# A change to a kernel

A Trainium2 kernel in raw Bass. Each change is traced through the code before it is run; then its result is given, and at the end why.

## The inputs

From the reference program:

~~~python
D_MODEL = 2048
BATCH = 1
SEQ = 256
DEPTH = 1
D_MIX = D_MODEL
MLSTM_WIDTH = D_MIX // 2
MLSTM_HEADS = 4
MLSTM_HEAD_DIM = MLSTM_WIDTH // MLSTM_HEADS
MLSTM_CHUNK = 128
CONV_WIDTH = 4
S5_WIDTH = D_MIX - MLSTM_WIDTH
S5_GROUP = 16
S5_GROUPS = S5_WIDTH // S5_GROUP
S5_STATE = 64
S5_DT_MIN = 1e-3
S5_DT_MAX = 1e-1
PEER_HEADS = 8
PEER_NKEYS = 128
PEER_EXPERTS = PEER_NKEYS * PEER_NKEYS
PEER_TOPK = 16
PEER_QDIM = 256
PEER_BLOCK = 128
RMS_EPS = 1e-6
N_IN = 4 * MLSTM_WIDTH + 2 * MLSTM_HEADS + S5_WIDTH
HEAD_DIM = 128
SB_HEADS = 6
SB_BLOCK = 128
DIL_GROUPS = ((128, 1), (512, 4), (2048, 16))
DIL_HEADS_PER_GROUP = 2
DIL_HEADS = DIL_HEADS_PER_GROUP * len(DIL_GROUPS)
GLA_HEADS = 4
GLA_DK = 128
GLA_DV = 256
GLA_GATE_RANK = 16
GLA_GATE_TAU = 16.0
GLA_CHUNK = 64
N_BRANCH = 3
D_FF = -(-8 * D_MODEL // (3 * 256)) * 256
N_MOD = 6
EPS = 1e-6
SB_W = SB_HEADS * HEAD_DIM
DIL_W = DIL_HEADS * HEAD_DIM
DIL_OUT_W = DIL_HEADS_PER_GROUP * HEAD_DIM
def setup_inputs(seed=0):
    out = dict(first_inputs(seed))
    for name, value in second_inputs(seed + 1).items():
        if name != "x":
            out[name + "_2"] = value
    return out
def setup_inputs(seed=0):
    import zlib
    import numpy as np
    out = dict(_drawn_inputs(seed))
    spreads = {}
    factors = {'s5_lambda_re': 47.088,
     'norm1_gain_2': 8.0,
     'norm2_gain_2': 8.0,
     'sb_q_gain_2': 34.215,
     'sb_k_gain_2': 30.419,
     'dil_q_gain_2': 8.0,
     'dil_k_gain_2': 8.0,
     'b_gla_a_2': 8.0,
     'gla_out_gain_2': 8.0}
    for name, (base, spread) in spreads.items():
        noise = np.random.default_rng([zlib.crc32(name.encode()), seed]).standard_normal(out[name].shape)
        drawn = base * np.exp(spread * noise) if base else spread * noise
        out[name] = __import__('jax').numpy.asarray(drawn.astype(out[name].dtype))
    for name, factor in factors.items():
        out[name] = (out[name] * factor).astype(out[name].dtype)
    return out
~~~

## The kernel

This version passes the check below. Parts that the changes do not touch are left out, as marked.

~~~python
import math
from contextlib import ExitStack
import numpy as np
import concourse.bass as bass
from concourse import mybir
from concourse.alu_op_type import AluOpType as ALU
F32 = mybir.dt.float32
F32R = mybir.dt.float32r
U32 = mybir.dt.uint32
ACT = mybir.ActivationFunctionType
AX = mybir.AxisListType.X
P = 128
NB = 512
KS = 4
SLOTS = 4
PARTS = 2
# ... lines 17 to 20 left out
def build(nc, a, out):
    T, D = a["x"].shape[1:]
    TT = T // P
    KD = D // P
    EPS = 1e-6
    W = a["mlstm_norm_g"].shape[1]
    H = a["b_gates"].shape[1] // 2
    DH = W // H
# ... lines 29 to 53 left out
    FF = a["w_ffn_out_2"].shape[1]
    NMOD = 6
    assert TT == 2 and HD == P and TC * SC == TILES and PS * 2 == P
    ctx = ExitStack()
    with ctx:
        def sb(name, shape, dt=F32):
            return ctx.enter_context(nc.sbuf_tensor(name, shape, dt))
        phase_sems = []
        def sem(name):
            phase_sems.append(nc.alloc_semaphore(name=name))
            return phase_sems[-1]
# ... lines 65 to 68 left out
        ps = [ctx.enter_context(nc.psum_tensor(f"bank{i}", [P, NB], F32)) for i in range(8)]
# ... lines 70 to 74 left out
        def place_at(name, words, dt=F32, at=None):
            if at is None:
                at = taken_at[0]
                taken_at[0] += words
            assert at + words <= ARENA, (name, at + words - ARENA)
            return nc.alloc_sbuf_tensor_at(name, [P, words], dt, offset=base + 4 * at), at
        SLAB = KS * NB
        ring_, ring_at = place_at("ring", SLOTS * SLAB)
        ring_low_, _ = place_at("ring_low", SLOTS * SLAB, F32R, ring_at)
        high_, parts_at = place_at("slab_high", PARTS * SLAB, F32R)
        low_, low_at = place_at("slab_low", PARTS * SLAB, F32R)
        parts_, _ = place_at("parts_scratch", 2 * PARTS * SLAB, F32, parts_at)
        spare, _ = place_at("slab_low_scratch", PARTS * SLAB, F32, low_at)
        res_, _ = place_at("res", TT * D)
        aTh_, aT_at = place_at("left_high", KD * T, F32R)
        aTl_, _ = place_at("left_low", KD * T, F32R)
        aTs, _ = place_at("left_scratch", 2 * KD * T, F32, aT_at)
        ident, _ = place_at("ident", P)
        ones, _ = place_at("ones", P)
        upto, _ = place_at("upto", P)
        causal, _ = place_at("causal", P)
        small, _ = place_at("small", 256)
        POOL = ARENA - taken_at[0] - TT * D
        pool, pool_at = place_at("pool", POOL)
        nat_, _ = place_at("nat", TT * D)
        def view(ap, shape):
            names = "abcd"[:len(shape)]
            return ap.rearrange(f"p ({' '.join(names)}) -> p {' '.join(names)}", **dict(zip(names, shape)))
# ... lines 103 to 106 left out
        res, nat = view(res_[:, :], [TT, D]), view(nat_[:, :], [TT, D])
        aTh, aTl = view(aTh_[:, :], [KD, T]), view(aTl_[:, :], [KD, T])
# ... lines 109 to 112 left out
            def take(self, *shape):
                n = int(np.prod(shape))
                ap = self.tensor[:, self.at:self.at + n]
                self.at += n
                assert self.at <= self.tensor.shape[1], self.at
                return view(ap, shape) if len(shape) > 1 else ap
        landed = [ctx.enter_context(nc.semaphore(f"slab_landed{i}")) for i in range(SLOTS)]
        slabs_used = ctx.enter_context(nc.semaphore("slabs_used"))
        high_done = ctx.enter_context(nc.semaphore("slab_high_parts"))
        low_done = ctx.enter_context(nc.semaphore("slab_low_parts"))
# ... lines 123 to 133 left out
        OB = D // NB
# ... lines 135 to 174 left out
        (FRONT, W_OUT, ADA_N, PEER_Q, ADA_R, MIX, GATES, BRANCH, W_OUT2, FFN_IN, FFN_OUT) = range(11)
        SECTIONS = [
            Section(len(front), 1, front_slab),
            Section(OB, 4, plain(a["w_out"][0])),
            Section(ROWS_NORM2, 4, plain(w_ada, FIRST_NORM2 * NB)),
            Section(PH * 2 * HALF // NB, 4, plain(a["peer_wq"][0])),
            Section(ROWS_ROUTE, 4, plain(w_ada, (ROWS - ROWS_ROUTE) * NB)),
# ... lines 182 to 188 left out
        first_slab = [0]
# ... lines 190 to 201 left out
        def split_index(g):
            return g - whole_before[g]
# ... lines 204 to 245 left out
        def slab(pe, g, outs, lhs, k0, start, stop):
            pe.wait_ge(low_done, split_index(g) + 1)
            last = slab_products(split_index(g) % PARTS, outs, lhs, k0, start, stop)
            last.then_inc(slabs_used, 1)
# ... lines 250 to 257 left out
        def slab_products(part, outs, lhs, k0, start, stop, ks=range(KS)):
# ... lines 259 to 268 left out
        def high_part(act, g, i=None):
# ... lines 270 to 276 left out
        def low_part(eng, g, i=None):
            n, up = split_index(g), 0 if i is None else i * 8
            eng.wait_ge(high_done, up + (n + 1))
            dst = ring_low[:, g % SLOTS] if is_in_place(g) else low[:, n % PARTS]
            eng.tensor_tensor(dst, ring[:, g % SLOTS], high[:, n % PARTS].bitcast(F32), ALU.subtract)\
               .then_inc(low_done, 1)
# ... lines 283 to 317 left out
        def modulate(pe, g, row, bank, first=True, final=True):
# ... lines 319 to 327 left out
        def high_left(n, b):
            return nc.scalar.copy(aTh[:, 2 * n:2 * n + 2, :].rearrange("p k t -> p (k t)"), ps[b][:, :])
        def low_left(n, b):
            c = slice(2 * n, 2 * n + 2)
            return nc.vector.tensor_tensor(aTl[:, c, :].rearrange("p k t -> p (k t)"), ps[b][:, :],
                                           aTh[:, c, :].rearrange("p k t -> p (k t)").bitcast(F32), ALU.subtract)
# ... lines 334 to 348 left out
                def then(ins):
                    ins.then_inc(s_const, 1)
                    n[0] += 1
                    g.wait_ge(s_const, n[0])
# ... lines 353 to 382 left out
            def _(act):
                act.wait_ge(s_sz, 1)
                act.wait_ge(s_cl, 16)
                nc.scalar.activation(spread[:, :, 31], stat[:, 0:KD], ACT.Silu).then_inc(s_cs, 1)
                act.wait_ge(s_cs, 1)
        def norm_phase(name, gain, scale=None, shift=None, dst=None, transposed=True, split=True, modulation=None, more=None):
# ... lines 389 to 393 left out
            s_hi, s_lo, s_mod = sem(name + "_high"), sem(name + "_low"), sem(name + "_modulation")
# ... lines 395 to 423 left out
                    def then(ins):
                        ins.then_inc(s_step, 1)
                        c[0] += 1
                        dve.wait_ge(s_step, c[0])
# ... lines 428 to 474 left out
        place = Places(pool)
# ... lines 476 to 562 left out
            def _(sp):
                later_loads(sp)
                stream_on(sp, U0, U0 + 8)
                sp.wait_ge(s_late, 64)
# ... lines 567 to 655 left out
                def then(ins):
                    ins.then_inc(s_lin, 1)
                    c[0] += 1
                    dve.wait_ge(s_lin, c[0])
# ... lines 660 to 745 left out
            def _(sp):
                stream_on(sp, S0, O0)
            @block.gpsimd
            def _(g):
                for c in range(1, SC):
                    if c >= 2:
                        g.wait_ge(s_st, c - 1)
                    tables(g, c)
# ... lines 754 to 808 left out
                def then(ins):
                    ins.then_inc(s_v5, 1)
                    n[0] += 1
                    dve.wait_ge(s_v5, n[0])
# ... lines 813 to 879 left out
            def _(sp):
                sp.dma_start(ng_row, a["mlstm_norm_g"][0].partition_broadcast(P)).then_inc(s_ngl, 16)
                stream_on(sp, O0, O0 + 4)
                sp.dma_start(res, a["x"][0].rearrange("(t p) d -> p t d", p=P)).then_inc(s_x, 16)
                stream_on(sp, O0 + 4, len(front))
                sp.wait_ge(s_x, 32)
# ... lines 886 to 889 left out
                def then(ins, mark=None):
                    ins.then_inc(s_m, 1)
                    n[0] += 1
                    m[mark] = n[0]
                    dve.wait_ge(s_m, n[0])
# ... lines 895 to 1173 left out
                def _(sp):
                    stream(sp, sec)
                @block.tensor
                def _(pe):
                    linear(pe, sec, [taken])
                @block.scalar
                def _(act):
                    high_blocks(act, sec, lambda b: None)
                @block.vector
                def _(dve):
                    def add(b):
                        dve.wait_ge(slabs_used, g0 + 4 * (b + 1))
                        for t in range(TT):
                            dst = res[:, t, b * NB:(b + 1) * NB]
                            nc.vector.tensor_tensor(dst, ps[(b % 2) * TT + t][:, :], dst, ALU.add).then_inc(taken, 1)
# ... lines 1189 to 1191 left out
        place = Places(pool)
# ... lines 1193 to 1212 left out
        def project_rows(name, sec, dst, more_sp=None):
# ... lines 1214 to 1217 left out
                def _(sp):
                    if more_sp:
                        more_sp(sp)
                    stream(sp, sec)
                @block.tensor
                def _(pe):
                    linear(pe, sec, taken)
# ... lines 1225 to 1230 left out
                def _(act):
                    high_blocks(act, sec, evac(act, nc.scalar.copy, 0))
                @block.vector
                def _(dve):
                    low_blocks(dve, sec, evac(dve, nc.vector.tensor_copy, 1))
# ... lines 1236 to 1243 left out
            def _(g):
                g.iota(iota16, pattern=[[1, TOPK]], base=0, channel_multiplier=0,
                       allow_small_or_imprecise_dtypes=True).then_inc(s_io, 1)
# ... lines 1247 to 1277 left out
            def _(dve):
                dve.wait_ge(s_skT, 1)
                nc.vector.tensor_copy(skT, view(ps[7][:, 0:2 * P], [2, P])).then_inc(s_skc, 1)
                dve.wait_ge(s_sc, 1)
                for b in range(4):
                    nc.vector.tensor_copy(aTs[:, b * NB:(b + 1) * NB], ps[b][:, :])
# ... lines 1284 to 1286 left out
        mod = nc.dram_tensor("modulation", (NMOD * D,), F32, kind="Internal").ap()
        mods = [mod[i * D:(i + 1) * D] for i in range(NMOD)]
        HB = HK // GB
        DKH = 2 * SBH + 2 * DLH
        place = Places(pool)
        sb_v, dil_v = place.take(TT, SBW), place.take(TT, DLW)
        gla_v, gla_r = place.take(TT, GV), place.take(TT, GV)
        oT_at = place.at
        sb_qk, dil_qk, gla_qk = place.take(TT, 2 * SBW), place.take(TT, 2 * DLW), place.take(TT, 2 * GK)
        oTh = view(place_at("mixed_high", KD * T, F32R, pool_at + oT_at)[0][:, :], [KD, T])
# ... lines 1297 to 1309 left out
        def pieces(b, t):
            at, out_, lo, hi = 0, [], b * NB, (b + 1) * NB
# ... lines 1312 to 1321 left out
        squares = [(parts_[:, 0:D], parts_[:, D:2 * D]), (rows_[0], rows_[1])]
# ... lines 1323 to 1332 left out
        s_sq, s_y, s_var, s_rt, s_rec = (sem("final_squares"), sem("final_gained"), sem("final_variances"),
                                         sem("final_roots"), sem("final_reciprocals"))
        s_res, s_nat, s_tr = sem("final_scaled"), sem("mix_normed"), sem("mix_transposed")
        s_hi, s_lo = sem("mix_left_high"), sem("mix_left_low")
        s_wa, s_ap = sem("rank_columns_landed"), sem("rank_products")
        s_pt = [sem("mix_taken_act"), sem("mix_taken_dve")]
        s5_, g0 = SECTIONS[MIX], first_slab[MIX]
# ... lines 1340 to 1349 left out
        with nc.Block() as block:
            @block.vector
            def _(dve):
                v = nc.vector
                n = [0]
                def then(ins):
                    ins.then_inc(s_r, 1)
                    n[0] += 1
                    dve.wait_ge(s_r, n[0])
# ... lines 1359 to 1413 left out
                def dots_of(t, lo, hi):
                    q = 2 * t
                    with dve.Fori(lo, hi) as i:
                        for r in range(GB):
                            dve.wait_ge(s_row[r], i * 16 + 16 * (q * HB + 1))
                            v.tensor_tensor_reduce(out=rows_[r], in0=rows_[r], in1=nat[:, t, :], scale=1.0,
                                                   scalar=0.0, op0=ALU.mult, op1=ALU.add,
                                                   accum_out=dots[:, r:r + 1]).then_inc(s_free, 1)
# ... lines 1422 to 1456 left out
                def normed(t, k):
# ... lines 1458 to 1466 left out
                def left_low(t, k):
                    ks, tok = slice(k * KS, (k + 1) * KS), slice(t * P, (t + 1) * P)
# ... lines 1469 to 1539 left out
            def _(g):
                def half(q, i, p, first):
                    t = q // 2
                    src = (a["peer_v"] if q % 2 else a["peer_u"])[0]
# ... lines 1544 to 1647 left out
        gate0, GATE_BLOCKS = first_slab[GATES], 3 * OB
        SPILLED = GATE_BLOCKS - 3
# ... lines 1650 to 1652 left out
        s_gate, s_spill = sem("gates_done"), sem("gates_spilled")
        at = {"SP": 0, "PE": 0, "ACT": 0, "DVE": 0}
        def gate_loads(sp, end):
            for m in range(at["SP"], end):
                b = m // 4 - 1
                if m % 4 == 0 and 0 <= b < SPILLED:
                    sp.wait_ge(s_gate, b + 1)
# ... lines 1660 to 1662 left out
        def gate_highs(act, end):
            for n in range(at["ACT"], end):
                if n % 4 == 1 and 0 <= n // 4 - 1 < GATE_BLOCKS:
                    sigmoid(act, n // 4 - 1)
                high_part(act, gate0 + n)
            at["ACT"] = end
        def sigmoid(act, b):
            act.wait_ge(slabs_used, gate0 + 4 * b + 4)
            if 0 < b < SPILLED:
                act.wait_ge(s_spill, 16 * b)
            for t in range(TT):
                dst = staged[:, t * NB:(t + 1) * NB] if b < SPILLED else last_gates[:, b - SPILLED, t, :]
                last = nc.scalar.activation(dst, ps[6 + t][:, :], ACT.Sigmoid)
            last.then_inc(s_gate, 1)
        def gate_lows(dve, end):
            for n in range(at["DVE"], end):
                low_part(dve, gate0 + n)
            at["DVE"] = end
        def gate_slabs(pe, end):
            for n in range(at["PE"], end):
                b, j = divmod(n, 4)
                if j == 0 and b:
                    pe.wait_ge(s_gate, b)
                pe.wait_ge(low_done, split_index(gate0 + n) + 1)
# ... lines 1687 to 1690 left out
                last.then_inc(slabs_used, 1)
            at["PE"] = end
        def in_place_product(g, k, o, lh, ll, first, final):
            hi = high[:, split_index(g) % PARTS, k, :]
            nc.tensor.matmul(o, lh, hi, start=first, stop=False)
            nc.tensor.matmul(o, lh, ring_low[:, g % SLOTS, k, :], start=False, stop=False)
            return nc.tensor.matmul(o, ll, hi, start=False, stop=final)
# ... lines 1698 to 1705 left out
        with nc.Block() as block:
            @block.sync
            def _(sp):
                gate_loads(sp, 8)
            @block.vector
            def _(dve):
                v = nc.vector
                n = [0]
                def then(ins, mark=None):
                    ins.then_inc(s_hs, 1)
                    n[0] += 1
                    hmarks[mark] = n[0]
                    dve.wait_ge(s_hs, n[0])
                def copy_pair(m):
                    dve.wait_ge(s_hT, m + 1)
                    for j in range(2):
                        _, _, dst, hh, gcol = heads[2 * m + j]
                        src = ps[m % 4][:, j * T:(j + 1) * T]
# ... lines 1724 to 1752 left out
            def _(act):
                def copy_pair(m):
                    act.wait_ge(s_hT, m + 1)
                    for j in range(2):
                        _, _, dst, hh, gcol = heads[2 * m + j]
                        src = ps[m % 4][:, j * T:(j + 1) * T]
# ... lines 1759 to 1768 left out
                nc.scalar.activation(qk_ss, qk_ss, ACT.Sqrt).then_inc(s_hr, 1)
# ... lines 1770 to 1775 left out
            def _(pe):
                for m in range(len(heads) // 2):
                    src = heads[2 * m][0]
                    if m and m % 4 == 0:
                        gate_slabs(pe, 4 + m // 4)
                    if src is not gla_qk:
                        pe.wait_ge(s_hn, 1 if src is sb_qk else 2)
# ... lines 1783 to 1798 left out
        with nc.Block() as block:
            @block.sync
            def _(sp):
                gate_loads(sp, 14)
# ... lines 1803 to 1815 left out
                def then(ins, mark=None):
                    ins.then_inc(s_ss, 1)
                    n[0] += 1
                    sm[mark] = n[0]
                    dve.wait_ge(s_ss, n[0])
# ... lines 1821 to 1852 left out
            def _(act):
# ... lines 1854 to 1862 left out
                for h in range(SBH):
                    act.wait_ge(s_so, h + 1)
                    nc.scalar.copy(oTh[:, h, :], ps[h][:, 0:T]).then_inc(s_oc, 1)
# ... lines 1866 to 1905 left out
        with nc.Block() as block:
            @block.sync
            def _(sp):
                gate_loads(sp, 21)
            @block.gpsimd
            def _(g):
                di = dist.bitcast(mybir.dt.int32)
                for c, d in enumerate(parts):
                    g.iota(di[:, d], pattern=[[-1, d.stop - d.start]], base=c * P, channel_multiplier=1).then_inc(s_di, 1)
# ... lines 1915 to 1918 left out
                def then(ins, mark=None):
                    ins.then_inc(s_ds, 1)
                    n[0] += 1
                    dk[mark] = n[0]
                    dve.wait_ge(s_ds, n[0])
# ... lines 1924 to 1982 left out
            def _(act):
                gate_highs(act, 18)
                act.wait_ge(s_ds, dk["max"])
                for h in range(DLH):
                    for c, d in enumerate(parts):
                        nc.scalar.activation(lg[:, h, d], lg[:, h, d], ACT.Exp, bias=dneg[:, h, c:c + 1],
                                             accum_out=dsum[:, h, c:c + 1]).then_inc(s_df, 1)
# ... lines 1990 to 1995 left out
                for j in range(DHG):
                    act.wait_ge(s_do, j + 1)
                    nc.scalar.copy(oTh[:, SBH + j, :], ps[obank[j]][:, 0:T]).then_inc(s_df, 1)
# ... lines 1999 to 2050 left out
        with nc.Block() as block:
            @block.sync
            def _(sp):
                sp.dma_start(ga_w[0:GR, :], a["w_gla_a_2"][0]).then_inc(s_gl_, 16)
                sp.dma_start(ga_b, a["b_gla_a_2"][0].partition_broadcast(P)).then_inc(s_gl_, 16)
                sp.dma_start(ggain, a["gla_out_gain_2"][0].partition_broadcast(P)).then_inc(s_gl_, 16)
                gate_loads(sp, 36)
                sp.wait_ge(s_gl_, 48)
# ... lines 2059 to 2071 left out
                def then(ins, mark=None):
                    ins.then_inc(s_gs, 1)
                    n[0] += 1
                    gm[mark] = n[0]
                    dve.wait_ge(s_gs, n[0])
# ... lines 2077 to 2163 left out
            def _(act):
# ... lines 2165 to 2175 left out
                gate_highs(act, 34)
                act.wait_ge(s_gs, gm["ss"])
                nc.scalar.activation(gss, gss, ACT.Sqrt).then_inc(s_gf, 1)
                nc.scalar.activation(gla_r, gla_r, ACT.Silu).then_inc(s_gf, 1)
                gate_highs(act, 36)
                for m in range(4):
                    act.wait_ge(s_gT2, m + 1)
                    k = SBH + DHG + 2 * m
                    nc.scalar.copy(oTh[:, k:k + 2, :].rearrange("p k t -> p (k t)"), ps[m][:, :]).then_inc(s_gc, 1)
                gate_highs(act, 38)
            @block.tensor
            def _(pe):
                for t in range(TT):
                    last = nc.tensor.transpose(ps[0][0:GR, t * P:(t + 1) * P], a_nat[:, t, :], ident[:, :])
# ... lines 2190 to 2200 left out
                for h in range(GH):
                    o, hs = ps[3 + h // 2], slice(h * P, (h + 1) * P)
# ... lines 2203 to 2208 left out
                for lv in range(LV + 1):
# ... lines 2210 to 2213 left out
                    for t in range(TT if lv < LV else 1):
                        for h in range(GH):
                            js, is_ = slice(t * P, (t + 1) * P), slice(t * P, (t + 1) * P)
                            if lv == LV:
                                is_ = slice(P, T)
# ... lines 2219 to 2234 left out
                for m in range(4):
                    for j in range(4):
                        k, t = 2 * m + j // 2, j % 2
                        last = nc.tensor.transpose(ps[m][:, j * P:(j + 1) * P], og[:, t, k * P:(k + 1) * P], ident[:, :])
                    last.then_inc(s_gT2, 1)
                gate_slabs(pe, 36)
        y = nat
        sg = [view(pool[:, at_:at_ + 3 * TT * NB], [3, TT, NB]) for at_ in (0, 3 * TT * NB, T2_at)] + [last_gates]
        ytmp = view(pool[:, 6 * TT * NB:7 * TT * NB], [TT, NB])
        assert 7 * TT * NB <= oT_at and OB == 4
        s_ga, s_free_bank = sem("gated_steps"), sem("branch_products_taken")
# ... lines 2246 to 2251 stand in the diff
                def read_back(n):
                    sp.wait_ge(s_spill, 16 * 3 * (n + 1))
                    sp.dma_start(sg[n].rearrange("p i t n -> p i (t n)"),
# ... lines 2255 to 2257 left out
                read_back(1)
                gate_loads(sp, 44)
                read_back(2)
# ... lines 2261 to 2268 stand in the diff
                        g = gate0 + B0 + 4 * nb + j
                        pe.wait_ge(low_done, split_index(g) + 1)
# ... lines 2271 to 2288 stand in the diff
                n = [0]
                def then(ins):
                    ins.then_inc(s_ga, 1)
                    n[0] += 1
                    dve.wait_ge(s_ga, n[0])
                def gate(nb, i):
                    dst, u = y[:, :, nb * NB:(nb + 1) * NB], 3 * nb + i
                    dve.wait_ge(slabs_used, gate0 + B0 + 4 * nb + ends[i] // KS + 1)
                    if nb < 3:
                        dve.wait_ge(s_back[nb], 16)
# ... lines 2299 to 2337 stand in the diff
                                         sem(name + "_stored"))
            s, g0 = SECTIONS[sec], first_slab[sec]
            out_v = out[0].rearrange("(t p) d -> p t d", p=P)
            with nc.Block() as block:
                @block.sync
                def _(sp):
                    sp.dma_start(gate_row, gate_row_src.partition_broadcast(P)).then_inc(s_row_, 16)
                    stream(sp, sec)
                    if store:
                        for b in range(s.blocks):
                            sp.wait_ge(s_gr2, b + 1)
                            c = slice(b * NB, (b + 1) * NB)
                            sp.dma_start(out_v[:, :, c], res[:, :, c]).then_inc(s_st, 16)
                        sp.wait_ge(s_st, 16 * s.blocks)
                @block.tensor
                def _(pe):
                    for b in range(s.blocks):
                        if b >= 2:
                            pe.wait_ge(s_gr, b - 1)
                        for j in range(s.per):
                            slab(pe, g0 + s.per * b + j, [(ps[(b % 2) * TT + t][:, :], t) for t in range(TT)], lhs,
                                 KS * j, j == 0, j == s.per - 1)
                @block.scalar
                def _(act):
                    high_blocks(act, sec, lambda b: None)
                @block.vector
                def _(dve):
                    def add(b):
                        if b == 0:
                            dve.wait_ge(s_row_, 16)
                        c = slice(b * NB, (b + 1) * NB)
                        dve.wait_ge(slabs_used, g0 + s.per * (b + 1))
                        for t in range(TT):
                            last = nc.vector.tensor_tensor(gtmp[:, b % 2, t, :], ps[(b % 2) * TT + t][:, :],
                                                           gate_row[:, c], ALU.mult)
                        last.then_inc(s_gr, 1)
# ... lines 2374 to 2476 stand in the diff
        "s5_b_re", "s5_b_im", "s5_c_re", "s5_c_im", "s5_d", "s5_glu_w", "w_out", "norm2_g", "peer_wq", "peer_subkeys",
        "peer_u", "peer_v", "final_g", "c_2", "w_ada_2", "b_ada_2", "norm1_gain_2", "norm2_gain_2", "w_in_2",
        "sb_q_gain_2", "sb_k_gain_2", "dil_q_gain_2", "dil_k_gain_2", "w_gla_a_2", "b_gla_a_2", "gla_out_gain_2",
# ... lines 2480 to 2496 left out
~~~

## The check

Each version is built for the chip and then run in the instruction-level simulator with its race detector on. The run must end, and the outputs must be finite and agree with the reference within bounds. A version can fail by a data race, a semaphore race, a deadlock, NaN or inf, wrong values, a read of memory that it has not written, or a refusal by the build. The simulator fills memory that was never written with NaN and refuses most reads of bytes that still belong to an earlier tile.

## Change 1, to the kernel above

~~~diff
--- before.py
+++ after.py
@@ -2246,6 +2246,32 @@
         s_back = [sem(f"gates_read_back{n}") for n in range(3)]
         B0 = 4 * GATE_BLOCKS
         ends = [sum(br_rows[:i + 1]) - 1 for i in range(3)]
+        BANKS = 3
+        gw, gf, nf = first_slab[W_OUT2], first_slab[FFN_IN], split_index(first_slab[FFN_IN])
+        place = Places(pool)
+        mix_gate, mix_tmp, norm_gain = place.take(D), place.take(2, TT, NB), place.take(D)
+        assert place.at <= 6 * TT * NB
+        place = Places(pool, oT_at)
+        norm_scale, norm_shift = place.take(D), place.take(D)
+        assert place.at <= oT_at + 2 * KD * T
+        place = Places(small, 64)
+        parts_of_squares, squares_of, var_of, root_of, inverse_of = (place.take(TT, OB), place.take(TT), place.take(TT),
+                                                                     place.take(TT), place.take(TT))
+        FC = FF // P
+        hTh = view(place_at("hidden_high", FC * T, F32R, pool_at)[0][:, :], [FC, T])
+        hTl = view(place_at("hidden_low", FC * T, F32R, pool_at + FC * T)[0][:, :], [FC, T])
+        prod_ = view(place_at("hidden_rows", TT * NB, F32, pool_at + 2 * FC * T)[0][:, :], [TT, NB])
+        pairs = SECTIONS[FFN_IN].blocks // 2
+        s_fa, s_fu, s_fT = sem("ffn_gates"), sem("ffn_products"), sem("ffn_transposed")
+        s_fh, s_fl = sem("ffn_high"), sem("ffn_low")
+        s_y, s_yT, s_yh, s_yl = sem("mixed_chunks"), sem("mixed_transposed"), sem("mixed_left_high"), sem("mixed_left_low")
+        s_mg, s_rows = sem("mixer_gate_landed"), sem("norm_rows_landed")
+        s_gr, s_gr2, s_sq = sem("mixer_gated"), sem("mixer_added"), sem("mixer_squares")
+        s_var, s_rt = sem("norm_variances"), sem("norm_roots")
+        s_n, s_nT = sem("norm_chunks"), sem("norm_transposed")
+        s_nh, s_nl = sem("norm_left_high"), sem("norm_left_low")
+        def chunk_of(src, t, n):
+            return src[:, t, n * NB:(n + 1) * NB]
         with nc.Block() as block:
             @block.sync
             def _(sp):
@@ -2261,8 +2287,60 @@
                 gate_loads(sp, B0 + 4 * OB)
                 for n in range(3):
                     sp.wait_ge(s_back[n], 16)
+                sp.wait_ge(s_free_bank, 6)
+                sp.dma_start(mix_gate, mods[2].partition_broadcast(P)).then_inc(s_mg, 16)
+                sp.dma_start(norm_gain, a["norm2_gain_2"][0].partition_broadcast(P)).then_inc(s_rows, 16)
+                sp.wait_ge(slabs_used, gw)
+                sp.dma_start(norm_scale, mods[4].partition_broadcast(P)).then_inc(s_rows, 16)
+                sp.dma_start(norm_shift, mods[3].partition_broadcast(P)).then_inc(s_rows, 16)
+                stream(sp, W_OUT2)
+                stream(sp, FFN_IN)
             @block.tensor
             def _(pe):
+                def y_transposes(n):
+                    pe.wait_ge(s_y, n + 1)
+                    if n == 0:
+                        pe.wait_ge(s_gate, GATE_BLOCKS)
+                    else:
+                        pe.wait_ge(s_yl, TT * n)
+                    for t in range(TT):
+                        for j in range(KS):
+                            last = nc.tensor.transpose(ps[6 + t][:, j * P:(j + 1) * P],
+                                                       y[:, t, (KS * n + j) * P:(KS * n + j + 1) * P], ident[:, :])
+                        last.then_inc(s_yT, 1)
+                def norm_transposes(n, t):
+                    pe.wait_ge(s_n, TT * n + t + 1)
+                    if n >= 2:
+                        pe.wait_ge(s_nl, TT * (n - 2) + t + 1)
+                    for j in range(KS):
+                        last = nc.tensor.transpose(ps[4 + n % 2 * TT + t][:, j * P:(j + 1) * P],
+                                                   nat[:, t, (KS * n + j) * P:(KS * n + j + 1) * P], ident[:, :])
+                    last.then_inc(s_nT, 1)
+                def hidden_transposes(i):
+                    pe.wait_ge(s_fu, i * 1)
+                    for k in range(4):
+                        for t in range(TT):
+                            last = nc.tensor.transpose(ps[4 + k // 2][:, (k % 2) * T + t * P:(k % 2) * T + (t + 1) * P],
+                                                       prod_[:, t, k * P:(k + 1) * P], ident[:, :])
+                    last.then_inc(s_fT, 1)
+                def pair(i, first, second=False):
+                    for p in range(2):
+                        for j in range(4):
+                            m = 4 * p + j
+                            if first and p == 0:
+                                for t in range(TT):
+                                    norm_transposes(j, t)
+                                pe.wait_ge(s_nl, TT * j + TT)
+                            if not first and p == 0 and j == 0:
+                                pe.wait_ge(s_fa, i * 1)
+                            if not first and p == 0 and j == 2:
+                                if not second:
+                                    pe.wait_ge(s_fl, i * 1 - 1)
+                                hidden_transposes(i)
+                            pe.wait_ge(low_done, i * 8 + (nf + m + 1))
+                            last = slab_products((nf + m) % PARTS, [(ps[2 * p + t][:, :], t) for t in range(TT)],
+                                                 left, 4 * j, j == 0, j == 3)
+                            last.then_inc(slabs_used, 1)
                 gate_slabs(pe, B0)
                 for nb in range(OB):
                     for j in range(4):
@@ -2271,18 +2349,94 @@
                         for kk in range(KS):
                             i, k = br_chunks[KS * j + kk]
                             u = 3 * nb + i
-                            if k == 0 and u == 3:
-                                pe.wait_ge(s_gate, GATE_BLOCKS)
-                            if k == 0 and u >= 4:
-                                pe.wait_ge(s_free_bank, u - 3)
+                            if k == 0 and u >= BANKS:
+                                pe.wait_ge(s_free_bank, u - BANKS + 1)
                             for t in range(TT):
                                 tok = slice(t * P, (t + 1) * P)
-                                last = in_place_product(g, kk, ps[u % 4 * TT + t][:, :], oTh[:, KS * j + kk, tok],
+                                last = in_place_product(g, kk, ps[u % BANKS * TT + t][:, :], oTh[:, KS * j + kk, tok],
                                                         oTl[:, KS * j + kk, tok], k == 0, k == br_rows[i] - 1)
                         last.then_inc(slabs_used, 1)
+                        if nb and j == 1:
+                            y_transposes(nb - 1)
+                for b in range(OB):
+                    if b < 2:
+                        pe.wait_ge(s_free_bank, 10 + b)
+                    else:
+                        pe.wait_ge(s_gr, b - 1)
+                    for j in range(4):
+                        if b == 0:
+                            if j == 3:
+                                y_transposes(3)
+                            pe.wait_ge(s_yl, TT * j + TT)
+                        slab(pe, gw + 4 * b + j, [(ps[(b % 2) * TT + t][:, :], t) for t in range(TT)], left,
+                             KS * j, j == 0, j == 3)
+                pair(0, True)
+                pair(1, False, True)
+                with pe.Fori(2, pairs) as i:
+                    pair(i, False)
+                pe.wait_ge(s_fl, pairs - 1)
+                hidden_transposes(pairs)
             @block.scalar
             def _(act):
-                gate_highs(act, B0 + 4 * OB)
+                def y_highs(n):
+                    for t in range(TT):
+                        act.wait_ge(s_yT, TT * n + t + 1)
+                        nc.scalar.copy(aTh[:, KS * n:KS * n + KS, t * P:(t + 1) * P], view(ps[6 + t][:, :], [KS, P]))\
+                          .then_inc(s_yh, 1)
+                def squares(b):
+                    act.wait_ge(s_gr2, b + 1)
+                    for t in range(TT):
+                        nc.scalar.activation(chunk_of(nat, t, b), chunk_of(res, t, b), ACT.Square,
+                                             accum_out=parts_of_squares[:, t, b:b + 1]).then_inc(s_sq, 1)
+                def norm_highs(n, t):
+                    act.wait_ge(s_nT, TT * n + t + 1)
+                    nc.scalar.copy(aTh[:, KS * n:KS * n + KS, t * P:(t + 1) * P],
+                                   view(ps[4 + n % 2 * TT + t][:, :], [KS, P])).then_inc(s_nh, 1)
+                def silu(i):
+                    act.wait_ge(slabs_used, i * 8 + (gf + 4))
+                    if not isinstance(i, int) or i:
+                        act.wait_ge(s_fT, i * 1)
+                    for t in range(TT):
+                        last = nc.scalar.activation(prod_[:, t, :], ps[t][:, :], ACT.Silu)
+                    last.then_inc(s_fa, 1)
+                def highs(i):
+                    act.wait_ge(s_fT, i + 1)
+                    for k in range(2):
+                        last = nc.scalar.copy(hTh[:, bass.ds(i * 4 + 2 * k, 2), :], view(ps[4 + k][:, :], [2, T]))
+                    last.then_inc(s_fh, 1)
+                def pair(i, first):
+                    for m in range(PARTS if first else 0, 8):
+                        if m == 6:
+                            silu(i)
+                        if m == 4 and not first:
+                            highs(i - 1)
+                        high_part(act, gf + m, None if isinstance(i, int) else i)
+                        if first and m < 4:
+                            for t in range(TT):
+                                norm_highs(m, t)
+                gate_highs(act, B0 + 4)
+                for nb in range(1, OB):
+                    gate_highs(act, B0 + 4 * nb + 4)
+                    y_highs(nb - 1)
+                for m in range(SECTIONS[W_OUT2].n):
+                    if m % 4 == 3 and m > 4:
+                        squares(m // 4 - 1)
+                    high_part(act, gw + m)
+                    if m == 1:
+                        y_highs(3)
+                nc.scalar.activation(root_of, inverse_of, ACT.Sqrt)
+                high_part(act, gf)
+                high_part(act, gf + 1)
+                squares(3)
+                act.wait_ge(s_var, 1)
+                nc.scalar.activation(root_of, var_of, ACT.Sqrt).then_inc(s_rt, 1)
+                for n in range(2):
+                    for t in range(TT):
+                        norm_highs(n, t)
+                pair(0, True)
+                with act.Fori(1, pairs) as i:
+                    pair(i, False)
+                highs(pairs - 1)
             @block.vector
             def _(dve):
                 v = nc.vector
@@ -2299,39 +2453,106 @@
                     else:
                         dve.wait_ge(s_gate, GATE_BLOCKS)
                     for t in range(TT):
-                        last = v.tensor_tensor((dst if i == 0 else ytmp)[:, t, :], ps[u % 4 * TT + t][:, :],
+                        last = v.tensor_tensor((dst if i == 0 else ytmp)[:, t, :], ps[u % BANKS * TT + t][:, :],
                                                sg[nb][:, i, t, :], ALU.mult)
                     last.then_inc(s_free_bank, 1)
                     dve.wait_ge(s_free_bank, u + 1)
-                    if i:
+                    if i == 1:
                         then(v.tensor_tensor(dst, dst, ytmp, ALU.add))
+                    if i == 2:
+                        v.tensor_tensor(dst, dst, ytmp, ALU.add).then_inc(s_y, 1)
+                def y_lows(n):
+                    for t in range(TT):
+                        dve.wait_ge(s_yh, TT * n + t + 1)
+                        c = slice(KS * n, KS * n + KS)
+                        v.tensor_tensor(aTl[:, c, t * P:(t + 1) * P], view(ps[6 + t][:, :], [KS, P]),
+                                        aTh[:, c, t * P:(t + 1) * P].bitcast(F32), ALU.subtract).then_inc(s_yl, 1)
+                def add(b):
+                    if b == 0:
+                        dve.wait_ge(s_mg, 16)
+                    c = slice(b * NB, (b + 1) * NB)
+                    dve.wait_ge(slabs_used, gw + 4 * (b + 1))
+                    for t in range(TT):
+                        last = v.tensor_tensor(mix_tmp[:, b % 2, t, :], ps[(b % 2) * TT + t][:, :], mix_gate[:, c], ALU.mult)
+                    last.then_inc(s_gr, 1)
+                    dve.wait_ge(s_gr, b + 1)
+                    v.tensor_tensor(res[:, :, c], res[:, :, c], mix_tmp[:, b % 2], ALU.add).then_inc(s_gr2, 1)
+                def normed(n, t):
+                    c = slice(n * NB, (n + 1) * NB)
+                    then(v.scalar_tensor_tensor(nat[:, t, c], res[:, t, c], inverse_of[:, t:t + 1], norm_gain[:, c],
+                                                ALU.mult, ALU.mult))
+                    v.tensor_tensor(nat[:, t, c], nat[:, t, c], norm_shift[:, c], ALU.add).then_inc(s_n, 1)
+                def norm_lows(n):
+                    for t in range(TT):
+                        dve.wait_ge(s_nh, TT * n + t + 1)
+                        c = slice(KS * n, KS * n + KS)
+                        v.tensor_tensor(aTl[:, c, t * P:(t + 1) * P], view(ps[4 + n % 2 * TT + t][:, :], [KS, P]),
+                                        aTh[:, c, t * P:(t + 1) * P].bitcast(F32), ALU.subtract).then_inc(s_nl, 1)
+                def product(i):
+                    dve.wait_ge(s_fa, i + 1)
+                    dve.wait_ge(slabs_used, i * 8 + (gf + 8))
+                    for t in range(TT):
+                        last = v.tensor_tensor(prod_[:, t, :], prod_[:, t, :], ps[2 + t][:, :], ALU.mult)
+                    last.then_inc(s_fu, 1)
+                def lows(i):
+                    dve.wait_ge(s_fh, i + 1)
+                    for k in range(2):
+                        c = bass.ds(i * 4 + 2 * k, 2)
+                        last = v.tensor_tensor(hTl[:, c, :], view(ps[4 + k][:, :], [2, T]), hTh[:, c, :].bitcast(F32),
+                                               ALU.subtract)
+                    last.then_inc(s_fl, 1)
+                def pair(i):
+                    for m in range(8):
+                        if m == 2:
+                            product(i - 1)
+                        if m == 4:
+                            lows(i - 1)
+                        low_part(dve, gf + m, i)
                 for nb in range(OB):
                     gate_lows(dve, B0 + 4 * nb + 4)
+                    if nb:
+                        y_lows(nb - 1)
                     gate(nb, 0)
                     gate(nb, 1)
-                    gate_lows(dve, min(B0 + 4 * nb + 6, B0 + 4 * OB))
+                    if nb < OB - 1:
+                        gate_lows(dve, B0 + 4 * nb + 6)
+                    else:
+                        low_part(dve, gw)
                     gate(nb, 2)
-        def transposed(name, src):
-            s_tr, s_hi = sem(name + "_transposed"), sem(name + "_high")
-            with nc.Block() as block:
-                @block.tensor
-                def _(pe):
-                    for n in range(8):
-                        for j in range(4):
-                            k, t = 2 * n + j // 2, j % 2
-                            last = nc.tensor.transpose(ps[n][:, j * P:(j + 1) * P], src[:, t, k * P:(k + 1) * P],
-                                                       ident[:, :])
-                        last.then_inc(s_tr, 1)
-                @block.scalar
-                def _(act):
-                    for n in range(8):
-                        act.wait_ge(s_tr, n + 1)
-                        high_left(n, n).then_inc(s_hi, 1)
-                @block.vector
-                def _(dve):
-                    for n in range(8):
-                        dve.wait_ge(s_hi, n + 1)
-                        low_left(n, n)
+                low_part(dve, gw + 1)
+                y_lows(3)
+                for m in range(2, SECTIONS[W_OUT2].n):
+                    if m % 4 == 2 and m >= 4:
+                        add(m // 4 - 1)
+                    low_part(dve, gw + m)
+                    if m == 8:
+                        dve.wait_ge(s_rows, 48)
+                        then(v.tensor_scalar(norm_scale, norm_scale, 1.0, None, ALU.add))
+                    if m == 11:
+                        then(v.tensor_tensor(norm_gain, norm_gain, norm_scale, ALU.mult))
+                low_part(dve, gf)
+                add(3)
+                low_part(dve, gf + 1)
+                dve.wait_ge(s_sq, TT * OB)
+                then(v.tensor_reduce(squares_of, parts_of_squares, AX, ALU.add))
+                v.tensor_scalar(var_of, squares_of, 1.0 / D, EPS, ALU.mult, ALU.add).then_inc(s_var, 1)
+                dve.wait_ge(s_rt, 1)
+                then(v.reciprocal(inverse_of, root_of))
+                normed(0, 0)
+                normed(0, 1)
+                for q in range(1, OB):
+                    normed(q, 0)
+                    norm_lows(q - 1)
+                    if q == 3:
+                        low_part(dve, gf + 2)
+                    normed(q, 1)
+                norm_lows(3)
+                for m in range(3, 8):
+                    low_part(dve, gf + m)
+                with dve.Fori(1, pairs) as i:
+                    pair(i)
+                product(pairs - 1)
+                lows(pairs - 1)
         def gated_residual(name, sec, lhs, gate_row_src, place, store=False):
             gate_row, gtmp = place.take(D), place.take(2, TT, NB)
             s_row_, s_gr, s_gr2, s_st = (sem(name + "_gate_landed"), sem(name + "_gated"), sem(name + "_added"),
@@ -2374,103 +2595,6 @@
                         dve.wait_ge(s_gr, b + 1)
                         nc.vector.tensor_tensor(res[:, :, c], res[:, :, c], gtmp[:, b % 2], ALU.add).then_inc(s_gr2, 1)
                     low_blocks(dve, sec, add)
-        transposed("y", nat)
-        gated_residual("mixer", W_OUT2, left, mods[2], Places(pool))
-        norm_phase("norm2b", a["norm2_gain_2"][0], mods[4], mods[3])
-        FC = FF // P
-        hTh = view(place_at("hidden_high", FC * T, F32R, pool_at)[0][:, :], [FC, T])
-        hTl = view(place_at("hidden_low", FC * T, F32R, pool_at + FC * T)[0][:, :], [FC, T])
-        prod_ = view(place_at("hidden_rows", TT * NB, F32, pool_at + 2 * FC * T)[0][:, :], [TT, NB])
-        g0 = first_slab[FFN_IN]
-        n0 = split_index(g0)
-        pairs = SECTIONS[FFN_IN].blocks // 2
-        s_fa, s_fu, s_fT = sem("ffn_gates"), sem("ffn_products"), sem("ffn_transposed")
-        s_fh, s_fl = sem("ffn_high"), sem("ffn_low")
-        with nc.Block() as block:
-            @block.sync
-            def _(sp):
-                stream(sp, FFN_IN)
-            @block.tensor
-            def _(pe):
-                def transposes(i):
-                    pe.wait_ge(s_fu, i * 1)
-                    for k in range(4):
-                        for t in range(TT):
-                            last = nc.tensor.transpose(ps[4 + k // 2][:, (k % 2) * T + t * P:(k % 2) * T + (t + 1) * P],
-                                                       prod_[:, t, k * P:(k + 1) * P], ident[:, :])
-                    last.then_inc(s_fT, 1)
-                def pair(i, first, second=False):
-                    for p in range(2):
-                        for j in range(4):
-                            m = 4 * p + j
-                            if not first and p == 0 and j == 0:
-                                pe.wait_ge(s_fa, i * 1)
-                            if not first and p == 0 and j == 2:
-                                if not second:
-                                    pe.wait_ge(s_fl, i * 1 - 1)
-                                transposes(i)
-                            pe.wait_ge(low_done, i * 8 + (n0 + m + 1))
-                            last = slab_products((n0 + m) % PARTS, [(ps[2 * p + t][:, :], t) for t in range(TT)],
-                                                 left, 4 * j, j == 0, j == 3)
-                            last.then_inc(slabs_used, 1)
-                pair(0, True)
-                pair(1, False, True)
-                with pe.Fori(2, pairs) as i:
-                    pair(i, False)
-                pe.wait_ge(s_fl, pairs - 1)
-                transposes(pairs)
-            @block.scalar
-            def _(act):
-                def silu(i):
-                    act.wait_ge(slabs_used, i * 8 + (g0 + 4))
-                    if not isinstance(i, int) or i:
-                        act.wait_ge(s_fT, i * 1)
-                    for t in range(TT):
-                        last = nc.scalar.activation(prod_[:, t, :], ps[t][:, :], ACT.Silu)
-                    last.then_inc(s_fa, 1)
-                def highs(i):
-                    act.wait_ge(s_fT, i + 1)
-                    for k in range(2):
-                        last = nc.scalar.copy(hTh[:, bass.ds(i * 4 + 2 * k, 2), :], view(ps[4 + k][:, :], [2, T]))
-                    last.then_inc(s_fh, 1)
-                def pair(i, first):
-                    for m in range(8):
-                        if m == 6:
-                            silu(i)
-                        if m == 4 and not first:
-                            highs(i - 1)
-                        high_part(act, g0 + m, None if isinstance(i, int) else i)
-                pair(0, True)
-                with act.Fori(1, pairs) as i:
-                    pair(i, False)
-                highs(pairs - 1)
-            @block.vector
-            def _(dve):
-                def product(i):
-                    dve.wait_ge(s_fa, i + 1)
-                    dve.wait_ge(slabs_used, i * 8 + (g0 + 8))
-                    for t in range(TT):
-                        last = nc.vector.tensor_tensor(prod_[:, t, :], prod_[:, t, :], ps[2 + t][:, :], ALU.mult)
-                    last.then_inc(s_fu, 1)
-                def lows(i):
-                    dve.wait_ge(s_fh, i + 1)
-                    for k in range(2):
-                        c = bass.ds(i * 4 + 2 * k, 2)
-                        last = nc.vector.tensor_tensor(hTl[:, c, :], view(ps[4 + k][:, :], [2, T]),
-                                                       hTh[:, c, :].bitcast(F32), ALU.subtract)
-                    last.then_inc(s_fl, 1)
-                def pair(i, first):
-                    for m in range(8):
-                        if not first and m == 2:
-                            product(i - 1)
-                        if not first and m == 4:
-                            lows(i - 1)
-                        low_part(dve, g0 + m, None if isinstance(i, int) else i)
-                pair(0, True)
-                with dve.Fori(1, pairs) as i:
-                    pair(i, False)
-                product(pairs - 1)
-                lows(pairs - 1)
         gated_residual("ffn", FFN_OUT, lambda k, t: (hTh[:, k, t * P:(t + 1) * P], hTl[:, k, t * P:(t + 1) * P]), mods[5],
                        Places(aTs), store=True)
 _INS = ["x", "norm1_g", "w_in", "b_gates", "conv_qk_w", "mlstm_norm_g", "s5_lambda_re", "s5_lambda_im", "s5_log_dt",
~~~

### Trace

1. Hunks in order.
- Hunk 1 adds BANKS = 3 and places mix_gate, mix_tmp, norm_gain (pool), norm_scale, norm_shift (pool from oT_at), the statistics (small from word 64), hTh, hTl, prod_, and about twenty semaphores.
- Hunk 2, sync: row loads after s_free_bank 6 and slabs_used gw, then the W_OUT2 and FFN_IN streams. Hunk 2, tensor: y_transposes (banks 6, 7), norm_transposes (banks 4 to 7), hidden_transposes (banks 4, 5), pair.
- Hunk 3: branch products rotate over three bank pairs; W_OUT2 and FFN loops join the block on PE and ACT.
- Hunk 4: the DVE gate signals s_y; y_lows, add, normed, norm_lows, product, lows and their order. `transposed` goes.
- Hunk 5: the old separate phases go.

2. Spaces. mix_gate 2048 + mix_tmp 2·2·512 = 2048 + norm_gain 2048 = 6144 words, and 6·TT·NB = 6144, so the first assert holds exactly. oT_at = 1536 + 1536 + 2048 + 2048 = 7168. The two norm rows fill 7168..11264, which is the oTh range. D_FF = 22·256 = 5632, so FC = 44 and hTh takes 0..11264, with the same three placements as before the change.

3. Do the row loads overwrite live data? `sp.wait_ge(s_free_bank, 6)` means u = 0..5 have been multiplied, so sg[0] and sg[1] (words 0..6144) are read out before mix_gate and norm_gain land. norm_scale and norm_shift land over oTh only after `sp.wait_ge(slabs_used, gw)`, which counts every branch slab. Both overlays are ordered.

4. Branch banks. u % 3 * 2 + t gives banks 0..5. Trip u = 3 reuses banks 0, 1 after s_free_bank 1; u = 7 reuses 2, 3 after 5; u = 11 reuses 4, 5 after 9. Banks 6, 7 belong to sigmoid until s_gate reaches GATE_BLOCKS = 12, and y_transposes(0) waits for exactly that, so the removed `u == 3` wait has a replacement. Sigmoid(11) is issued at n = 49, inside gate_highs(act, B0 + 4) with B0 = 48.

5. Branch loop by hand. The row counts are 6, 2, 8, so ends = 5, 7, 15. Trip nb = 0 on DVE: lows to B0+3, gate(0,0), gate(0,1), lows to B0+5, gate(0,2) with s_y = 1. Trip nb = 1 on PE: j = 0 needs s_free_bank 1, j = 1 needs 2, then y_transposes(0) needs s_y 1. ACT finishes the highs to B0+7 and then y_highs(0). DVE finishes the lows to B0+7, then y_lows(0), then gate(1,0). No wait in this trip points forward, because y_transposes(0) sits after j = 1 and DVE's gate(0,2) stands before it. Trips 2 and 3 have the same shape. At nb = 3 DVE runs gate_lows to B0+15, y_lows(2), gate(3,0), gate(3,1), `low_part(dve, gw)`, gate(3,2). The high of gw follows y_highs(2) on ACT, so that turn is served.

6. The seam into W_OUT2. Can the last chunk, y_transposes(3), be reached? PE at b = 0:
- `pe.wait_ge(s_free_bank, 10 + b)` wants 10, given by gate(3,0).
- j = 0: s_yl ≥ 2, then slab gw with its low_done wait. j = 1: s_yl ≥ 4, slab gw+1.
- j = 2: `pe.wait_ge(s_yl, TT * j + TT)` wants 6, given by y_lows(2). Then slab(gw + 2) runs `pe.wait_ge(low_done, split_index(g) + 1)`.
- j = 3: only here `if j == 3: y_transposes(3)` is issued.

7. Who gives low_done for gw + 2? DVE after gate(3,2) issues `low_part(dve, gw + 1)`, then `y_lows(3)`, and only then `for m in range(2, SECTIONS[W_OUT2].n)` with low_part(gw + 2). y_lows(3) begins with `dve.wait_ge(s_yh, TT * n + t + 1)`, that is s_yh ≥ 7. The six earlier increments come from y_highs(0..2). The seventh comes from y_highs(3) on ACT, placed after `high_part(act, gw + m)` at m = 1, and it waits for s_yT ≥ 7.

8. Who gives the seventh s_yT? y_transposes(0..2) give six. The seventh belongs to y_transposes(3), which PE issues after slab gw + 2. PE waits there for the low part of gw + 2, DVE waits in y_lows(3) before issuing it, and ACT waits in y_highs(3) before even the high part of gw + 2. The Trainium skill's architecture page says each engine has its own instruction stream and synchronizes only through semaphores; a blocked wait on each stream therefore cannot be passed by the later one.

9. Could low_done already be high enough? Each low_part adds one. After low_part(gw + 1) it stands at split_index(gw + 1) + 1. whole_before lies in left-out lines, yet low_part waits for `high_done` at n + 1 and selects buffers by this index for every W_OUT2 slab, while the PE calls slab for each. The section is treated as split throughout, so gw + 2 needs one increment more. The other side does not open either: s_yT has no other incrementer in the printed code, nor has s_yh.

10. The remaining places, briefly. W_OUT2 b = 1 waits for s_free_bank 11, which releases banks 2, 3 of u = 10; b = 2 waits for s_gr 1. In the FFN start, PE j = 0 needs s_nl 2; DVE runs normed(0,0), normed(0,1), normed(1,0), norm_lows(0), with ACT's norm_highs(0) ready. low_part(gf + 2) comes after norm_lows(2), and PE wants s_nl 6 first, so that chain advances. hidden_transposes(1) takes banks 4, 5 only after product(0), which follows norm_lows(3).

11. `nc.scalar.activation(root_of, inverse_of, ACT.Sqrt)` reads inverse_of (small words 78, 79) before this block writes it. Whether an earlier phase wrote those words is in left-out lines. It stands on ACT behind y_highs(3), so it is never reached.

12. Weighing. The cycle in steps 6 to 8 is independent of timing: PE in slab gw + 2, DVE in y_lows(3), ACT in y_highs(3). It is met on every schedule, before the Sqrt read and before the whole FFN part. Nothing printed earlier in the block shows a race or an illegal operand. The forecast is a deadlock, with the run unable to end.

Verdict before the run: it deadlocks (chance of passing: 3 in 100).

### Result

The version deadlocked.

~~~text
DeadlockException: Deadlock detected!
simulate(): machine quiescent with 48 timeline(s) still parked — deadlock:
  core 0 I-10688: parked on SemWait { wait: SyncWait { sync_type: semaphore, id: 106, ant_name: Some("slab_low_parts"), wait_mode: sem_ge_imm, wait_value: Some(159), wait_reg: None }, receive_overhead_ns: 29 }
  core 0
~~~

## Trying a fix

Steps 6 to 8 of the trace already found this cycle. The parked wait on `slab_low_parts` for 159 is likely the PE's wait for slab gw + 2; the other parked timelines are cut off. `y_transposes(3)` must precede that slab, matching its place after gw + 1 on ACT and DVE.

~~~diff
--- before.py
+++ after.py
@@ -2366,5 +2366,5 @@
                     for j in range(4):
                         if b == 0:
-                            if j == 3:
+                            if j == 2:
                                 y_transposes(3)
                             pe.wait_ge(s_yl, TT * j + TT)
~~~

Before gw + 2, the PE needs only s_y 4 from `gate(3, 2)` and s_yl 6 from `y_lows(2)`, both ahead of `low_part(dve, gw + 1)`. ACT and DVE can then finish chunk 3 and serve gw + 2. No count or space changes, and the later seams advance by hand. The risk left is what the deadlock hid: the first Sqrt reads `inverse_of`, whose earlier writer is not printed, and races in the long merged block. Chance of passing: 80 in 100.

The patched version stopped with an error in the simulator.

~~~text
AssertionError: Valid range for Sqrt on the Scalar Engine is [0.0, 3.32306998946229e35], got -13.188676
~~~

### A second try, on top of the first

The parked waits are gone, so the first cause held; the deadlock had hidden another fault. A Sqrt now receives -13.188676, outside its valid range. Behind `y_highs(3)`, ACT runs `nc.scalar.activation(root_of, inverse_of, ACT.Sqrt)`, a line that hunk 3 added. In this block `inverse_of`, words 78 and 79 of `small`, is first written by `v.reciprocal(inverse_of, root_of)`, which waits for the later Sqrt of `var_of`. The early Sqrt therefore reads a leftover, likely from an earlier phase. The later one reads a mean of squares plus EPS, which cannot be negative. The early result is overwritten unread, so the line likely only brings in the Sqrt table. A repair must supply a written input in range. `ident`, the identity for the transposes, holds only zeros and ones and keeps the early Sqrt in place.

~~~diff
--- before.py
+++ after.py
@@ -2425,5 +2425,5 @@
                     if m == 1:
                         y_highs(3)
-                nc.scalar.activation(root_of, inverse_of, ACT.Sqrt)
+                nc.scalar.activation(root_of, ident[:, 0:TT], ACT.Sqrt)
                 high_part(act, gf)
                 high_part(act, gf + 1)
~~~

Two columns of `ident` match the shape of `root_of` and lie inside Sqrt's range, and nothing in this block writes them. No semaphore count or space changes. The later Sqrt overwrites `root_of` on the same engine before `s_rt` releases the reciprocal, so values do not depend on the early one. The FFN seam and its overlays in `pool` have likely not run to the end yet; a race there is the main remaining risk. Chance of passing: 85 in 100.

The patched version passed the check.

The run confirms that both faults are gone in simulation; on a chip it was not run. Moving the transposes cures the deadlock. Reading `ident` removes the out-of-range input that the simulator refused; it changes no output, since the early result is never read. "`y_transposes(3)` must precede that slab" is too strong: moving the ACT and DVE steps past gw + 2 would also do. "A repair must supply a written input" is too: the unread Sqrt could go. That `ident` holds zeros and ones guesses at left-out lines.

## Why change 1 failed

The rule comes from the code: a stream cannot pass its own blocked wait, so a consumer may not stand before the producer that feeds it through the other engines. Before the change, `transposed("y", nat)` had a block of its own and finished before `gated_residual` began W_OUT2. The printed orders let the move to `j == 2` alone open the ring, and the first try's run bore this out.

The Trainium skill's debugging page lists an unsatisfiable set of waits as a cause of hangs, so a chip would be harmed too.

The second fault has its own rule, which is the simulator's: it checks the range of a Sqrt's input when the instruction runs, even where the result is unused. Since the later Sqrt overwrites `root_of` before the reciprocal reads it, the early result could not reach the outputs. The removed lines show no such early Sqrt; most of the body of `norm_phase`, which did the old norm, is left out.

The trace in hindsight. The forecast was right. Steps 6 to 8 decided it.

Step 9 rested on left-out lines, since `whole_before` and `is_in_place` are not printed; the deadlock, and its end once the transposes moved, agree with its reading that one more increment was missing. Step 5 took the row counts 6, 2, 8 without a printed `br_rows`.

Step 11 named a second doubt, the `ACT.Sqrt` read of `inverse_of` before this block writes it. The first try's run reached a Sqrt with a negative input, and the patched version, which reads `ident` there, passed. So the doubt was justified. The finite value points to a leftover in those words rather than memory never written, though its writer is not printed.

To carry over. When separate phases are merged into one block, list each engine's issue order at the seam and check that no consumer placed before a producer on one engine is fed, through the other engines, by that same producer.
